# A change to a kernel

A Trainium2 kernel in raw Bass. Each change is traced through the code before it is run; then its result is given, and at the end why.

## The inputs

From the reference program:

~~~python
D_MODEL = 1024
BATCH = 1
SEQ = 256
DEPTH = 2
DA_HEADS = 4
DA_HEAD_DIM = 64
DA_QK_WIDTH = DA_HEADS * 2 * DA_HEAD_DIM
DA_WIDTH = DA_HEADS * 2 * DA_HEAD_DIM
MLA_HEADS = 8
MLA_Q_RANK = 256
MLA_KV_RANK = 128
MLA_NOPE = 64
MLA_ROPE = 32
MLA_V = 64
MLA_QK = MLA_NOPE + MLA_ROPE
MLA_WIDTH = MLA_HEADS * MLA_V
SSM_D_INNER = D_MODEL
SSM_HEAD_DIM = 64
SSM_HEADS = SSM_D_INNER // SSM_HEAD_DIM
SSM_GROUPS = 4
SSM_STATE = 128
SSM_CONV = 4
SSM_CHUNK = 128
SSM_CONV_DIM = SSM_D_INNER + 2 * SSM_GROUPS * SSM_STATE
FFN_DIM = 2816
FFN_CONV = 3
REL_BUCKETS = 32
REL_MAX_DIST = 128
ROPE_THETA = 10000.0
Q_BLOCK = 128
EPS = 1e-6
_IN_SIZES = (DA_QK_WIDTH, DA_QK_WIDTH, DA_WIDTH, MLA_Q_RANK, MLA_KV_RANK, MLA_ROPE,
             SSM_D_INNER, SSM_CONV_DIM, SSM_HEADS, 3 * D_MODEL)
IN_COLS = sum(_IN_SIZES)
_IN_OFFSETS = tuple(int(v) for v in np.cumsum(_IN_SIZES)[:-1])
f32 = jnp.float32
MEM_LEN = 256
HEAD_DIM = 64
N_CONV_GROUPS = 6
CONV_WIDTH = 31
N_Q_HEADS = 6
def setup_inputs(seed=0):
    out = dict(first_inputs(seed))
    for name, value in second_inputs(seed + 1).items():
        if name != "x":
            out[name + "_2"] = value
    return out
def setup_inputs(seed=0):
    import zlib
    import numpy as np
    out = dict(_drawn_inputs(seed))
    spreads = {}
    factors = {'norm_mix': 3.55,
     'norm_ffn': 2.746,
     'da_q_norm': 8.0,
     'da_k_norm': 8.0,
     'da_subln': 7.075,
     'mla_q_a_norm': 8.0,
     'mla_kv_a_norm': 8.0,
     'mla_q_norm': 8.0,
     'mla_k_norm': 8.0,
     'ssm_conv_b': 4.984,
     'ssm_d': 3.295,
     'ssm_norm': 5.755,
     'ffn_conv_b': 3.103,
     'ffn1_norm_2': 5.519,
     'mix_norm_2': 4.972,
     'conv_b_2': 3.063,
     'conv_ln_g_2': 5.706,
     'conv_ln_b_2': 6.28,
     'swa_q_norm_2': 8.0,
     'swa_k_norm_2': 8.0,
     'swa_sinks_2': 36.6,
     'mem_norm_2': 8.0,
     'mem_q_norm_2': 8.0,
     'mem_k_norm_2': 8.0,
     'ffn2_norm_2': 6.052}
    for name, (base, spread) in spreads.items():
        noise = np.random.default_rng([zlib.crc32(name.encode()), seed]).standard_normal(out[name].shape)
        drawn = base * np.exp(spread * noise) if base else spread * noise
        out[name] = __import__('jax').numpy.asarray(drawn.astype(out[name].dtype))
    for name, factor in factors.items():
        out[name] = (out[name] * factor).astype(out[name].dtype)
    return out
~~~

## The kernel

This version passes the check below. Parts that the changes do not touch are left out, as marked.

~~~python
from contextlib import ExitStack
import numpy as np
import concourse.bass as bass
from concourse import mybir
F32 = mybir.dt.float32
I32 = mybir.dt.int32
F32R = mybir.dt.float32r
ALU = mybir.AluOpType
ACT = mybir.ActivationFunctionType
AX = mybir.AxisListType.X
P = 128
T = 256
NC = T // P
D = 1024
KD = D // P
# ... lines 16 to 20 left out
RING = 3
TURN = RING if RING % 2 == 0 else 2 * RING
UNIT = KD * P
SLOT = 3 * UNIT
TPS = 24
def proj(kind, *js):
    return [("proj", kind, j) for j in js]
def attention(units, at):
    steps = [("scores", "", 0), ("scores", "", 1)]
    for u in range(units + 2):
        if u < units:
            steps += [("soft", "", u)]
        if 1 <= u <= units:
            steps += [("prob", "", u - 1)]
        if u < len(at):
            steps += at[u]
        if 1 <= u <= units:
            steps += [("turn", "", u - 1)]
        if u + 2 < units:
            steps += [("scores", "", u + 2)]
        if u >= 2:
            steps += [("values", "", u - 2)]
    return steps
def spread(projs, norms, ropes=(), delay=3):
    after = [[] for _ in projs]
    last = {key: projs.index(("proj", *of)) for key, of in norms}
    for key, _ in norms:
# ... lines 48 to 54 left out
def deal(items, counts):
    items, out = list(items), []
    for n in counts[:-1]:
        out.append(items[:n])
# ... lines 59 to 61 left out
XBC_EARLY = 2
FILL_AT = (1, 1, 2, 1, 1, 1, 1, 2, 1, 1, 2, 1, 1, 1, 1, 3, 0, 0)
# ... lines 64 to 67 left out
       + Z[2 * n + 1]]
AT1 = deal(proj("xbc", *range(XBC_EARLY, 16)) + proj("gate", *range(8)), FILL_AT)
for u, n in ((7, 0), (11, 1)):
    AT1[u] = [("sq", "sub", n)] + AT1[u]
# ... lines 72 to 77 stand in the diff
                   [(("cq", 0), ("cq", 1)), (("ckv", 0), ("ckv", 0))]
                   + [(("q", n), ("qk", 2 * n + 1)) for n in range(2)]
                   + [(("k", n), ("qk", 2 * n + 5)) for n in range(2)]
# ... lines 81 to 99 stand in the diff
        rest, mixed, n = made[BIAS_EARLY:], [], 0
        for s in out:
# ... lines 102 to 115 stand in the diff
BRANCH_A = [[("branch", "brA", k) for k in range(4 * n, 4 * n + 4)] for n in range(2)]
STEPS1B = ([("silu", "", 0)] + GATES[0] + [("dt", "", 0)]
           + [s for n in range(5) for s in [("xt", "", n)] + GATES[1 + n]]
           + [("dt", "", 1)] + [s for g in range(4) for s in [("cb", "", g)] + GATES[6 + g]]
# ... lines 120 to 129 left out
def split_units(steps):
    units = []
# ... lines 132 to 140 left out
    after = {early[u]: [] for u in early}
    for u in range(len(units)):
        at = early[u] if u < AHEAD else ("proj" if units[u - AHEAD][-1][0] == "gate" else "branch", *units[u - AHEAD][-1])
        after[at] = after.get(at, []) + [("wsplit", "", u)]
    for at, step in [(("cb", "", 3), ("ysplit", "", 0)), (("y", "", 2), ("xsplit", "", 0)), (("y", "", 4), ("xsplit", "", 1)),
                     (("y", "", 6), ("xsplit", "", 2)), (("branch", "brB", 3), ("xsplit", "", 3))] \
            + [(("branch", "brC", min(k + 1, KD - 1)), ("msplit", "", k)) for k in range(KD)]:
        after[at] = after.get(at, []) + [step]
# ... lines 149 to 163 left out
STEPS2 = (after_each(spread(PROJ2 + proj("qm", 0), [(("qb", 0), ("q", 2)), (("qa", 0), ("q", 1)), (("mk", 0), ("mk", 1))],
                            [(("qb", 0), ("", 1)), (("qa", 0), ("", 0))], 3),
                     {2: [("conv2", "", 0)], 6: conv(0), 7: conv(1), 8: conv(2), 10: conv(3), 13: conv(4)})
          + [("vt", "v", 0), ("vt", "v", 1)]
          + attention(10, [
              proj("qm", 1) + [("sq", "qm", 0)] + conv(5), proj("mv", 0) + [("sum", "qm", 0), ("rs", "qm", 0)],
              proj("mv", 1) + conv(6), [("vt", "mv", 0), ("vt", "mv", 1)] + conv(7), [], [], [],
# ... lines 171 to 173 left out
def ranges(blocks, first_tile):
    at, t = {}, first_tile
    for kind, j, n in blocks:
        at[kind, j] = (t, t + n)
        t += n
# ... lines 179 to 185 stand in the diff
        before = t1
    return marks
def head_of(u):
    return None if u < 8 and u % 2 == 0 else u // 2 if u < 8 else u - 4
def numbered(steps, *wanted):
    return {s: i for i, s in enumerate(s for s in steps if s[0] in wanted)}
class Plan1:
    def __init__(self, layer):
        self.a = steps1a(layer)
        self.units = split_units(STEPS1B)
        self.b = with_splits(STEPS1B, self.units)
        order = self.a + self.b
        self.mix = [(kind, j, j if step == "pad" else WIDTH.get(kind, 8)) for step, kind, j in order
                    if step in ("proj", "branch", "pad", "ada")]
        self.tiles, self.end = ranges(self.mix, 0)
# ... lines 201 to 210 stand in the diff
TILES2, END2 = ranges(MIX2, NJ * TPS)
MIX2_SLOTS = -(-(END2 - NJ * TPS) // TPS)
SLOTS2 = NJ + MIX2_SLOTS + NJ
USED2 = used_marks(MIX2, TILES2, NJ * TPS, (NJ + MIX2_SLOTS) * TPS)
USED2 = {key: (t1 - NJ * TPS, n) for key, (t1, n) in USED2.items()}
# ... lines 216 to 218 left out
    at, n = {}, 0
    for name, width in fields:
        at[name] = n
# ... lines 222 to 238 left out
def build(nc, A, out):
    ctx = ExitStack()
    with ctx:
        def sb(name, shape, dt=F32):
            return ctx.enter_context(nc.sbuf_tensor(name, shape, dt))
        bank = [ctx.enter_context(nc.psum_tensor(f"bank{i}", [P, 512], F32)) for i in range(8)]
        with nc.sbuf_tensor("ring", [P, RING, SLOT], F32) as ring:
# ... lines 246 to 252 left out
        ones = sb("ones", [P, P])
# ... lines 254 to 261 left out
        cact = sb1("cact", [P, KD, 32])
        mods, acols = sb1("mods", [P, LAYERS, 48]), sb1("acols", [P, LAYERS, 16])
        work = {}
        def open_work(low_views=()):
# ... lines 266 to 268 left out
            with nc.sbuf_tensor(f"work{phases['n']}", [P, SPACE], F32) as work["W"]:
# ... lines 270 to 279 left out
        def cut(n, shape=None):
            a = used["at"]
            used["at"] += n
            assert used["at"] <= SPACE, used["at"]
            v = work["W"][:, a:a + n]
            if shape is None:
                return v
            if len(shape) == 2:
                return v.rearrange("p (a b) -> p a b", a=shape[0])
            return v.rearrange("p (a b c) -> p a b c", a=shape[0], b=shape[1])
        sems = {}
        scope, chain, scope_name = [ctx], {}, {"n": 0, "now": ""}
        def S(name):
            if name not in sems:
                sems[name] = scope[-1].enter_context(nc.semaphore(name + scope_name["now"]))
            return sems[name]
        full = [S(f"slot_full{i}") for i in range(RING)]
# ... lines 297 to 320 left out
        class Engine:
            def __init__(self, eng, name):
                self.e, self.sem, self.name = eng, S(name + "_chain"), name
            def link(self, ins):
                chain[self.name] = chain.get(self.name, 0) + 1
                ins.then_inc(self.sem, 1)
                self.e.wait_ge(self.sem, chain[self.name])
        sum_bank = bank[6]
        def next_squares(act, tag, done):
            for j in range(KD):
                if done is not None:
                    act.wait_ge(*done(j))
                act.activation(h[:, j, :], x[:, j, :], ACT.Square).then_inc(S(tag + "_next_squares"), 1)
            act.wait_ge(S(tag + "_next_squares"), KD)
        def next_sum(pe, tag, j):
            pe.wait_ge(S(tag + "_next_squares"), j + 1)
            pe.matmul(sum_bank[:, 0:T], ones[:, :], h[:, j, :], start=j == 0,
# ... lines 338 to 356 stand in the diff
        def pieces(tiles, base):
            out, t = [], tiles[0]
            while t < tiles[1]:
                end = min(tiles[1], (t // TPS + 1) * TPS)
                out.append((base + t // TPS, t % TPS * P, (end - t) * P, (t - tiles[0]) * P))
                t = end
            return out
        def need(pe, seen, base, t0, t1):
            for g in range(base + t0 // TPS, base + (t1 - 1) // TPS + 1):
                if g not in seen:
                    seen.add(g)
                    pe.wait_ge(full[g % RING], 16 * (g // RING + 1))
        def norm_pe(pe, tag, ps, hbuf=h):
# ... lines 370 to 374 left out
        def norm_act(act, a, tag, ps, src, hbuf=h, rs=rs_x):
# ... lines 376 to 382 left out
        def refine(dve, v, ps, rs, spare, width, read, count):
            dve.scalar_tensor_tensor(spare, ps, width * EPS, rs, ALU.add, ALU.mult).then_inc(read, 1)
# ... lines 385 to 387 left out
        def norm_dve(dve, v, tag, ps, src, weight, dst, last, hbuf=h, rs=rs_x):
            dve.wait_ge(S(tag + "_rs"), 1)
            refine(dve, v, ps[:, 0:T], rs[:, :], hbuf[:, KD - 1, :], D, S(tag + "_read"), 1)
            for j in range(KD):
                dve.scalar_tensor_tensor(dst[:, j, :], src[:, j, :], weight(j), rs[:, :], ALU.mult,
                                         ALU.mult).then_inc(S(tag + last), 1)
# ... lines 394 to 398 left out
        def ffn_pe(pe, tag, conv, final):
            def narrow_pass(j, half, w_, part, start, stop, waits=()):
                for k in range(KD):
                    for name in waits:
                        pe.wait_ge(S(tag + name), k + 1)
                    c0 = half * UNIT + k * P
# ... lines 405 to 407 left out
            def wide_high(j, half, waits=()):
                for k in range(KD):
                    for name in waits:
                        pe.wait_ge(S(tag + name), k + 1)
                    c0 = half * UNIT + k * P
                    pe.matmul(up_out(j, half, False), w_hi[:, j % 2, c0:c0 + P], hh[:, k, :, :], start=k == 0,
                              stop=False)
            def wide_low(j, half):
                for k in range(KD):
                    c0 = half * UNIT + k * P
# ... lines 418 to 452 left out
            def down(j, n, first=False, last=False):
                pe.wait_ge(S(tag + "_down_lo"), n)
                pe.wait_ge(S(tag + "_g_lo"), n)
                for m_ in range(KD):
                    for p_, (w_, g_) in enumerate(((w_hi, g_hi), (w_hi, g_lo), (w_lo, g_hi))):
                        c0 = 2 * UNIT + m_ * P
                        mm = pe.matmul(acc[m_ // 2][:, m_ % 2 * T:m_ % 2 * T + T], w_[:, j % 2, c0:c0 + P],
                                       g_[:, j % 2, :],
                                       start=first and m_ % 2 == 0 and p_ == 0, stop=last and p_ == 2,
                                       skip_group_check=True)
# ... lines 463 to 482 left out
        def ffn_act(act, a, tag, base, conv):
            def one(j, n, w, peel=False, full_n=None):
                first = 2 if peel else 0
# ... lines 486 to 531 left out
        def ffn_dve(dve, tag, base, conv):
            def one(j, n, w, peel=False, more=True):
# ... lines 534 to 548 left out
                else:
                    for half in range(2):
                        dve.wait_ge(S(tag + "_part"), n * 2 + (half - 1))
                        dst = cv[:, j % 2, half, :]
                        dve.tensor_tensor(dst, up_out(j, half, conv)[:, 0:T], dst,
                                          ALU.add).then_inc(S(tag + ("_whole" if half else "_sum_a")), 1)
                    for half in range(2):
                        dve.wait_ge(S(tag + ("_whole" if half else "_sum_a")), n)
                        dst = cv[:, j % 2, half, :]
# ... lines 558 to 578 left out
        def ffn(tag, base, conv, weight, shift, finish, more, load=None, final=None):
# ... lines 580 to 588 left out
            with phase, nc.Block() as block:
                @block.sync
                def _(sp):
# ... lines 592 to 595 left out
                def _(pe):
# ... lines 597 to 601 left out
                def _(act):
# ... lines 603 to 625 left out
                def _(pool):
                    slot = base % RING
                    pool.wait_ge(full[slot], 16 * (base // RING + 1))
                    units = [slice(0, UNIT), slice(UNIT, 2 * UNIT)]
# ... lines 630 to 634 left out
                def _(dve):
# ... lines 636 to 674 left out
                    for j in range(KD):
                        dve.wait_ge(S(tag + "_acc"), j // 2 + 1)
                        dve.scalar_tensor_tensor(x[:, j, :], acc[j // 2][:, j % 2 * T:j % 2 * T + T], finish(j),
                                                 x[:, j, :], ALU.mult, ALU.add).then_inc(S(tag + "_x"), 1)
# ... lines 679 to 692 left out
        def mixer1(layer):
            plan, base = PLANS[layer], BASE1[layer]
            NSEQ, RSEQ, TSEQ, ASEQ, TILES1, USED1 = plan.nseq, plan.rseq, plan.tseq, plan.aseq, plan.tiles, plan.used
# ... lines 696 to 714 left out
            rows = cut(1024, (2, 512))
# ... lines 716 to 719 left out
            assert used["at"] <= gates_at + 24 * T
            used["at"] = keep
            qk, vat, vbt = cut(8 * T, (8, T)), cut(4 * T, (2, 512)), cut(4 * T, (2, 512))
            cq, ckv = cut(2 * T, (2, T)), cut(T)
            qb, kb = cut(8 * T, (8, T)), cut(8 * T, (8, T))
            probs, pt = cut(1152, (3, 384)), cut(768, (2, 384))
# ... lines 726 to 731 stand in the diff
            NORM = {("cq", 0): (slice(0, P), ones[:, :], cq[:, 0:2, :], 256, "qan"),
                    ("ckv", 0): (slice(0, P), ones[:, :], ckv, 128, "kvan")}
            for n in range(2):
                NORM["q", n] = (slice(0, P), C("ones64", P), qk[:, 2 * n:2 * n + 2, :], 64, "qn")
                NORM["k", n] = (slice(0, P), C("ones64", P), qk[:, 2 * n + 4:2 * n + 6, :], 64, "kn")
                NORM["sub", n] = (slice(0, P), ones[:, :], ya[:, 2 * n:2 * n + 2, :], 128, "subln")
            for n in range(4):
                NORM["mq", n] = (R96, ones[R96, 0:96], qb[R96, 2 * n:2 * n + 2, :], 96, "mqn")
                NORM["mk", n] = (R96, ones[R96, 0:96], kb[R96, 2 * n:2 * n + 2, :], 96, "mkn")
                NORM["ssm", n] = (slice(0, P), ones[:, :], xc[:, 2 * n:2 * n + 2, :], 256, "ssm_norm")
            def flat(ap):
                return ap.rearrange("p a t -> p (a t)") if len(ap.shape) == 3 else ap
            def norm_sq_act(act, key):
                n = NSEQ[key]
                parts, _, src, _, _ = NORM[key]
# ... lines 747 to 750 left out
            def norm_sum_pe(pe, key):
                n = NSEQ[key]
                parts, matrix, src, _, name = NORM[key]
                w_ = flat(src).shape[-1]
                row_norm_pe(pe, n, parts, matrix, sqb[parts, n % 2, 0:w_], name in ("qan", "ssm_norm"))
            def norm_rs_act(act, a, key):
                n = NSEQ[key]
                parts, _, src, width, name = NORM[key]
# ... lines 759 to 766 left out
            def norm_apply_dve(dve, v, key):
                n = NSEQ[key]
                parts, _, src, width, name = NORM[key]
# ... lines 770 to 773 left out
                if name in ("qan", "ssm_norm"):
                    for a_ in range(2):
                        col = p1(name, a_) if name == "qan" else p1(name, 2 * key[1] + a_)
                        ins = dve.scalar_tensor_tensor(src[:, a_, :], src[:, a_, :], col, rsb[:, n % 2, 0:T],
                                                       ALU.mult, ALU.mult)
                        ins.then_inc(S("norm_done") if a_ else S("norm_half"), 1)
# ... lines 780 to 784 left out
            order = plan.a + plan.b
# ... lines 786 to 788 left out
            def first_half():
                with nc.Block() as block:
                    @block.sync
                    def _(sp):
                        if layer == 0:
                            sp.dma_start(c_raw, A["c"]).then_inc(S("c_in"), 16)
                            fetch(sp, 0)
                            for n, name in enumerate(("pos1", "pos2")):
# ... lines 797 to 800 left out
                            fetch(sp, 1)
                            fetch(sp, 2)
                            sp.dma_start(x[:, :, :], A["x"]).then_inc(S("x_in"), 16)
                            for g in range(3, RING):
                                fetch(sp, g)
# ... lines 806 to 812 stand in the diff
                            pe.wait_ge(S("pool_set"), 3)
                            pe.wait_ge(S("cact_ready"), 1)
                        steps_pe(pe, plan.a)
                    @block.scalar
                    def _(act):
                        a = Engine(act, "act")
                        if layer == 0:
# ... lines 820 to 822 left out
                            act.activation(cact[:, :, 0], c_sig, ACT.Copy).then_inc(S("cact_ready"), 1)
                        steps_act(act, a, plan.a)
                    @block.gpsimd
                    def _(pool):
                        if layer == 0:
                            pool.memset(ones[:, :], 1.0).then_inc(S("pool_set"), 1)
                            pool.memset(eps[:, :], EPS).then_inc(S("pool_set"), 1)
                            pool.memset(cact[:, :, :], 0.0).then_inc(S("pool_set"), 1)
# ... lines 831 to 836 stand in the diff
            def start_act(act, a):
                if layer == 0:
                    act.preload_act_table_set("natural_log_exp_and_others")
                    act.wait_ge(S("s_next_sum"), KD)
                norm_rs_of(act, a, "m", sum_bank, rs_x)
                if layer == 0:
# ... lines 843 to 848 left out
            def start_dve(dve, v):
                norm_dve(dve, v, "m", sum_bank, x, lambda j: acol[:, j:j + 1], h, "_scaled")
                lam = PAR1["lam"]
                prod = tmp256[:, 0:128]
# ... lines 853 to 855 left out
                dve.tensor_reduce(lamc[:, 0:2], prod.rearrange("p (a b) -> p a b", a=2), AX,
                                  ALU.add).then_inc(S("lam_dots"), 1)
# ... lines 858 to 862 left out
            def trig_dve(dve, v):
# ... lines 864 to 870 left out
                for n, name in enumerate(("invf1", "invf2")):
# ... lines 872 to 889 left out
                    dve.tensor_scalar(turn, turn, -1.0, np.pi / 2, ALU.mult, ALU.add).then_inc(S("angle"), 1)
                v.link(dve.tensor_tensor(reld[:, 4:128], relb[:, 4:128], relb[:, 0:124], ALU.subtract))
                for hd in range(4):
                    dve.tensor_scalar(bias[:, hd, :], C("causal", 384), relb[:, hd:hd + 1], None,
                                      ALU.add).then_inc(S("bias_steps"), 1)
            def bias_dve(dve, b):
# ... lines 896 to 898 left out
                for hd in range(4):
                    dve.wait_ge(S("bias_steps"), 4 * (b - 1) + hd + 1)
                    dve.scalar_tensor_tensor(bias[:, hd, :], hot, reld[:, 4 * b + hd:4 * b + hd + 1],
                                             bias[:, hd, :], ALU.mult, ALU.add).then_inc(S("bias_steps"), 1)
# ... lines 903 to 909 left out
            def ada_pe(pe, pair, k):
                i = ASEQ[pair]
                if k == 0 and i >= 2:
                    pe.wait_ge(S("ada_kept"), i - 1)
                t0, t1 = TILES1[pair, k]
                need(pe, seen, base, t0, t1)
                for r in range(4):
                    t = t0 + 4 * r
                    assert t // TPS == (t + 3) // TPS
                    c0 = t % TPS * P
                    m = pe.matmul(bank[3 + i % 2][32 * r:32 * r + 32, :], cact[:, k, :],
# ... lines 921 to 926 stand in the diff
                eng.wait_ge(S("norm_done"), max(NSEQ[k] for k in keys) + 1)
            units = plan.units
            unit_of = {b: n for n, blocks in enumerate(units) for b in blocks}
            unit_tiles = [(TILES1[blocks[0]][0], TILES1[blocks[-1]][1]) for blocks in units]
            by_pool = lambda n: units[n][0][0] == "gate"
            made = lambda n: len(pieces(unit_tiles[n], base))
# ... lines 933 to 935 left out
            def weights_free(eng, n):
                if n >= AHEAD:
                    eng.wait_ge(S("tiles_used"), USED1[units[n - AHEAD][-1]][0])
            def weights_low(dve, n):
                for i, (g, c0, cols, at) in enumerate(pieces(unit_tiles[n], base)):
                    dve.wait_ge(high_sem(n), high_count(n) + i + 1)
                    dve.tensor_tensor(ring_low[:, g % RING, c0:c0 + cols], ring[:, g % RING, c0:c0 + cols],
                                      w_high[:, n % AHEAD, at:at + cols], ALU.subtract).then_inc(S("w_low"), 1)
            def split_product(pe, b, ps, high, low):
                n, (t0, t1) = unit_of[b], TILES1[b]
                first = b in (("out", 0), ("gate", 8))
# ... lines 947 to 952 left out
                order = [(p_, k) for p_ in range(3) for k in wide] if b != ("out", 0) else \
                    [(p_, k) for k in wide for p_ in range(3)]
                waited = False
                for i, (p_, k) in enumerate(order):
# ... lines 957 to 959 left out
                    if first and p_ < 2:
                        name = ("m_" if b[0] == "out" else "h_") + ("low" if p_ else "high")
                        pe.wait_ge(S(name), k + 1)
                    c0 = (t0 + k - unit_tiles[n][0]) * P
                    g, r0 = (base + (t0 + k) // TPS) % RING, (t0 + k) % TPS * P
                    w_ = ring_low[:, g, r0:r0 + P] if p_ == 2 else w_high[:, n % AHEAD, c0:c0 + P]
                    m = pe.matmul(ps, w_, (low if p_ == 1 else high)[:, k, :], start=i == 0, stop=i == len(order) - 1)
# ... lines 967 to 977 stand in the diff
                        if ASEQ[kind] == 0 and layer == 0:
                            pe.wait_ge(S("con_in"), 16)
                        if i >= 1:
                            pe.wait_ge(S("tp_free"), i)
                        for b_ in range(4):
                            m = pe.transpose(bank[5][:, b_ * P:b_ * P + P], rows[:, ASEQ[kind] % 2, b_ * P:b_ * P + P],
                                             C("ident", P))
                        m.then_inc(S("tp_ready"), 1)
                    elif step in ("proj", "branch"):
                        t0, t1 = TILES1[kind, j]
# ... lines 988 to 998 left out
                        ps = bank[i % 2]
# ... lines 1000 to 1033 left out
                        m.then_inc(S("tiles_used"), USED1[kind, j][1])
# ... lines 1035 to 1044 left out
                    elif step == "vt":
                        i = TSEQ[step, kind, j]
                        pe.wait_ge(S("pj_free"), 1 + (pj_index["va", 3] if kind == "va" else pj_index["uv", 3]))
                        if i >= 1:
                            pe.wait_ge(S("tp_free"), i)
                        src = vaf if kind == "va" else vbf
                        for b_ in range(4):
                            m = pe.transpose(bank[5][:, b_ * P:b_ * P + P], src[:, b_, j * P:j * P + P], C("ident", P))
                        m.then_inc(S("tp_ready"), 1)
                    elif step == "scores":
# ... lines 1055 to 1061 stand in the diff
                        if j < 8:
                            hd, rows_ = j // 2, slice(64 * (j % 2), 64 * (j % 2) + 64)
                            q_, k_ = qk[rows_, hd, :], qk[rows_, 4 + hd, :]
                        else:
# ... lines 1066 to 1069 left out
                    elif step == "turn" and head_of(j) is not None:
                        i = TSEQ[step, kind, j]
                        pe.wait_ge(S("prob_ready"), head_of(j) + 1)
                        pe.wait_ge(S("tp_free"), i)
# ... lines 1074 to 1076 left out
                        m.then_inc(S("tp_ready"), 1)
                    elif step == "values" and head_of(j) is not None:
                        n = head_of(j)
                        pe.wait_ge(S("tp_free"), turned(n) + 1)
# ... lines 1081 to 1091 left out
                        pe.matmul(ov[out_rows, 0:T], v_[0], pt[:, n % 2, 0:T], start=True, stop=False,
                                  skip_group_check=True)
                        pe.matmul(ov[out_rows, P:T], v_[1], pt[:, n % 2, T:T + P], start=False, stop=True,
                                  skip_group_check=True).then_inc(S("pv_done"), 1)
                    elif step == "dt" and j == 1:
                        i = TSEQ[step, kind, j]
                        pe.wait_ge(S("w_ready"), 1)
                        pe.wait_ge(S("tp_free"), i)
# ... lines 1100 to 1102 left out
                        m.then_inc(S("tp_ready"), 1)
                    elif step == "xt":
                        i = TSEQ[step, kind, j]
                        pe.wait_ge(S("tp_free"), i)
                        c, first = (j // 2, 4 * (j % 2)) if j < 4 else (0, 8)
                        pe.wait_ge(S("xc_silu"), (first + 4) // 2)
# ... lines 1109 to 1111 left out
                        m.then_inc(S("tp_ready"), 1)
                    elif step == "cb":
                        if j == 0:
                            pe.wait_ge(S("xc_silu"), 8)
                            pe.wait_ge(S("xw_ready"), 1)
                            pe.wait_ge(S("tp_free"), TSEQ["xt", "", 4] + 1)
# ... lines 1118 to 1135 left out
                    elif step == "y":
# ... lines 1137 to 1143 left out
                        for hh in range(2):
                            r = 2 * j + hh
                            out_rows, cols = slice(64 * hh, 64 * hh + 64), slice(64 * r, 64 * r + 64)
                            M = seg[:, j % 2, hh, :]
                            pe.matmul(ov[out_rows, 0:P], xt[:, 0, cols], M[:, 0:P], start=True, stop=True,
                                      skip_group_check=True)
                            pe.matmul(ov[out_rows, P:T], xt[:, 1, cols], M[:, P:T], start=True, stop=False,
                                      skip_group_check=True)
                            m = pe.matmul(ov[out_rows, P:T], prev[:, r // 4, r % 4 * 64:r % 4 * 64 + 64],
                                          cme[:, j % 2, hh, :], start=False, stop=True, skip_group_check=True)
# ... lines 1154 to 1157 left out
            def steps_act(act, a, steps):
                for step, kind, j in steps:
                    if step == "trig":
                        trig_act(act)
                        act.wait_ge(S("x_in"), 16)
# ... lines 1163 to 1169 stand in the diff
                            act.wait_ge(S("tp_ready"), TSEQ[[s for s in TSEQ if s[0] == "adat"][i - 2]] + 1)
                        act.activation(rows[:, i % 2, :], bank[3 + i % 2][:, :], ACT.Copy).then_inc(S("ada_kept"), 1)
                    elif step == "proj":
                        i = pj_index[kind, j]
                        act.wait_ge(S("tiles_used"), USED1[kind, j][0])
# ... lines 1175 to 1177 left out
                        dst = {"qk": lambda: qk[:, j, :], "va": lambda: vaf[:, j, :], "cq": lambda: cq[:, j, :],
# ... lines 1179 to 1181 left out
                        act.activation(dst[0:m_rows, :], bank[i % 2][0:m_rows, 0:T], ACT.Copy).then_inc(S("pj_free"), 1)
                    elif step == "sq":
                        blocks = {"q": [("qk", 2 * j + 1)], "k": [("qk", 2 * j + 5)], "cq": [("cq", 1)],
                                  "ckv": [("ckv", 0)], "mq": [("uq", 2 * j + 1)], "mk": [("uk", 2 * j + 1)]}
                        if kind in blocks:
                            act.wait_ge(S("pj_free"), pj_index[blocks[kind][0]] + 1)
# ... lines 1188 to 1194 left out
                    elif step == "vt":
                        i = TSEQ[step, kind, j]
                        act.wait_ge(S("tp_ready"), i + 1)
                        act.activation((vat if kind == "va" else vbt)[:, j, :], bank[5][:, :],
                                       ACT.Copy).then_inc(S("tp_free"), 1)
                    elif step == "soft":
                        act.wait_ge(S("max_ready"), j + 1)
                        for c, cols in enumerate((slice(0, 128), slice(128, 384))):
                            ins = act.activation(probs[:, j % 3, cols], probs[:, j % 3, cols], ACT.Exp,
                                                 bias=nm[:, j % 2, c:c + 1], accum_out=sm[:, j % 2, c:c + 1])
                        ins.then_inc(S("exp_done"), 1)
                    elif step == "turn" and head_of(j) is not None:
                        n = head_of(j)
                        act.wait_ge(S("tp_ready"), TSEQ[step, kind, j] + 1)
                        if n >= 2:
                            act.wait_ge(S("pv_done"), n - 1)
                        act.activation(pt[:, n % 2, 0:384], bank[5][:, 0:384], ACT.Copy).then_inc(S("tp_free"), 1)
                    elif step == "values" and head_of(j) is not None:
                        n = head_of(j)
                        if n < 4 or n % 2:
                            o = n if n < 4 else 4 + (n - 4) // 2
                            act.wait_ge(S("pv_done"), n + 1)
                            act.activation((ya if n < 4 else yb)[:, o % 4, :], bank[6 + o % 2][:, 0:T],
                                           ACT.Copy).then_inc(S("ov_free"), 1)
                    elif step == "wsplit" and not by_pool(j):
                        weights_free(act, j)
                        for g, c0, cols, at in pieces(unit_tiles[j], base):
                            act.wait_ge(full[g % RING], 16 * (g // RING + 1))
                            act.activation(w_high[:, j % AHEAD, at:at + cols], ring[:, g % RING, c0:c0 + cols],
                                           ACT.Copy).then_inc(high_sem(j), 1)
                    elif step == "ysplit":
                        for n, src in enumerate((ya, yb)):
                            act.activation(flat(y_high[:, 4 * n:4 * n + 4, :]), flat(src),
                                           ACT.Copy).then_inc(S("y_high"), 1)
                    elif step == "xsplit":
                        norm_ready(act, ("ssm", j))
                        act.activation(flat(xc_high[:, 2 * j:2 * j + 2, :]), flat(xc[:, 2 * j:2 * j + 2, :]),
                                       ACT.Copy).then_inc(S("xc_high"), 1)
# ... lines 1233 to 1259 left out
                    elif step == "dt" or step == "xt":
                        i = TSEQ[step, kind, j]
                        act.wait_ge(S("tp_ready"), i + 1)
                        if step == "dt":
                            ins = act.activation(dcol[:, :], bank[5][:, 0:80], ACT.Copy)
                        elif j < 4:
                            ins = act.activation(xt[:, j // 2, (j % 2) * 512:(j % 2) * 512 + 512], bank[5][:, :], ACT.Copy)
                        else:
                            ins = act.activation(bmt, bank[5][:, :], ACT.Copy)
# ... lines 1269 to 1281 left out
            def steps_dve(dve, v, steps):
                for step, kind, j in steps:
# ... lines 1284 to 1289 left out
                    elif step == "adat":
                        at, pair = ada_of(kind)
# ... lines 1292 to 1300 left out
                        if pair != 1:
                            nw, c0 = (("norm_mix", 8), None, ("norm_ffn", 0))[pair]
# ... lines 1303 to 1306 left out
                    elif step == "proj" and kind == "xbc":
# ... lines 1308 to 1311 left out
                        for k in (2, 1, 0):
                            ins = dve.scalar_tensor_tensor(xc[:, j, :], xh[:, j % 2, k:k + T], w(k), xc[:, j, :],
# ... lines 1314 to 1320 left out
                    elif step == "rope":
# ... lines 1322 to 1325 left out
                        RR = slice(64, 96)
# ... lines 1327 to 1329 left out
                        for a_ in range(2):
                            ins = dve.tensor_tensor(rt[:, a_, :], rot[:, a_, :], sin1[RR, :], ALU.mult)
# ... lines 1332 to 1336 left out
                    elif step == "soft":
# ... lines 1338 to 1341 left out
                        add = bias[:, j // 2, :] if j < 8 else C("causal", 384)
# ... lines 1343 to 1436 left out
                        dve.wait_ge(S("tiles_used"), USED1[kind, j][0])
# ... lines 1438 to 1450 left out
            HR = slice(32, 48)
# ... lines 1452 to 1467 left out
                    stream_loop(sp, base + plan.a_slots, base + plan.slots + RING, S("tiles_used"),
                                TPS * (plan.a_slots - RING + 1), TPS)
# ... lines 1470 to 1512 left out
        def mixer2(layer):
# ... lines 1514 to 1530 left out
            NORM = {"mk": (mk, ["mkn", "mkn"]), "qa": (qk[:, 0:2, :], ["qn", "qn"]),
# ... lines 1532 to 1554 left out
                    stream_loop(sp, base + NJ + RING, base + NJ + MIX2_SLOTS + RING, S("tiles_used"), TPS, TPS)
# ... lines 1556 to 1576 left out
                            m.then_inc(S("tiles_used"), USED2[kind, j][1])
# ... lines 1578 to 1672 left out
                            act.wait_ge(S("tiles_used"), USED2[kind, j][0])
# ... lines 1674 to 1826 left out
                            dve.wait_ge(S("tiles_used"), USED2[kind, j][0])
# ... lines 1828 to 1849 left out
        for layer in range(LAYERS):
# ... lines 1851 to 1869 left out
        for layer in range(LAYERS):
# ... lines 1871 to 1887 left out
def pad_to(w, rows=None, cols=None):
# ... lines 1889 to 1895 left out
        dst[s] = np.stack(flat[s * TPS:(s + 1) * TPS], 1).reshape(P, SLOT)
# ... lines 1897 to 1900 left out
    plan = PLANS[l]
    w = I["w_in"][l]
    cut = np.cumsum([0, 512, 512, 512, 256, 128, 32, 1024, 2048, 16, 3072])
# ... lines 1904 to 1915 left out
    for pair in "m0", "m1", "m2", "n0":
        if (pair, 0) in plan.tiles:
            w_ = I["ada_w"][l + (pair[0] == "n")][:, 2048 * int(pair[1]):2048 * int(pair[1]) + 2048]
            source[pair] = tiles_of(w_).transpose(1, 0, 2, 3)
    tiles = [np.zeros((n, P, P), np.float32) if kind == "" else source[kind][:, j] for kind, j, n in plan.mix]
# ... lines 1921 to 1952 left out
    cut = np.cumsum([0, 384, 384, 384, 128, 128, 256])
    ca, cg, q, k, v, qm = (w[:, a:b] for a, b in zip(cut[:-1], cut[1:]))
    mkv = I["w_mem_kv_2"][l]
    pairs = [h_ for i in range(3) for h_ in (i, 3 + i)]
# ... lines 1957 to 1961 left out
    tiles = (ffn_tiles(I["ffn1_w1_2"][l], I["ffn1_w3_2"][l], I["ffn1_w2_2"][l])
             + [source[kind][:, j] for kind, j, n in MIX2]
             + [np.zeros(((NJ + MIX2_SLOTS) * TPS - END2, P, P), np.float32)]
             + ffn_tiles(I["ffn2_w1_2"][l], I["ffn2_w3_2"][l], I["ffn2_w2_2"][l]))
# ... lines 1966 to 2016 left out
def layout(I):
    I = {k: np.asarray(v) for k, v in I.items()}
    feat = lambda a: np.ascontiguousarray(a.reshape(T, KD, P).transpose(2, 1, 0))
    A = {"x": feat(I["x"][0]), "c": np.ascontiguousarray(I["c"][0].reshape(KD, P).T),
         "rel": np.ascontiguousarray(np.broadcast_to(I["rel_bias"].reshape(1, 128), (P, 128))),
         "con": constants()}
    for n, key in (("pos1", "positions"), ("pos2", "positions_2")):
        A[n] = np.ascontiguousarray(np.broadcast_to(I[key][0][None], (P, T)))
# ... lines 2025 to 2045 left out
~~~

## The check

Each version is built for the chip and then run in the instruction-level simulator with its race detector on. The run must end, and the outputs must be finite and agree with the reference within bounds. A version can fail by a data race, a semaphore race, a deadlock, NaN or inf, wrong values, a read of memory that it has not written, or a refusal by the build. The simulator fills memory that was never written with NaN and refuses most reads of bytes that still belong to an earlier tile.

## Change 1, to the kernel above

~~~diff
--- before.py
+++ after.py
@@ -72,6 +72,11 @@
     AT1[u + 1] = AT1[u + 1] + [("sum", "sub", n), ("rs", "sub", n)]
 def ada(pair, *ks):
     return [("ada", pair, k) for k in ks]
+ADA_EARLY = (13, 9)
+def by_gpsimd(pair):
+    return pair != "m0"
+def column_steps(pair):
+    return [("adas", pair, 0), ("adat", pair, 0)]
 def steps1a(layer):
     early = proj("cq", 0, 1) + proj("ckv", 0) + proj("krdt", 0) + proj("qk", *range(8)) + proj("va", 0, 1)
     steps = spread(early + MLA + proj("xbc", *range(XBC_EARLY)),
@@ -81,19 +86,30 @@
                    + [(("m" + c, n), ("u" + c, 2 * n + 1)) for n in range(4) for c in "qk"],
                    [(("m" + c, n), (c, n)) for n in range(4) for c in "qk"])
     pairs = ["m1", "m2"] + (["n0"] if layer + 1 < LAYERS else [])
-    chunks = [c for pair in pairs for c in [ada(pair, k) for k in range(KD)]]
-    chunks = [c + ([("adat", c[0][1], 0)] if c[0][2] == KD - 1 else []) for c in chunks]
+    chunks = [("ada", pair, k) for pair in pairs for k in range(KD)]
+    early_chunks = ADA_EARLY[layer]
     total = sum(WIDTH.get(s[1], 8) for s in steps if s[0] == "proj")
-    out, t, given = [], 0, 0
+    out, t, given, due = [], 0, 0, []
     for s in steps:
         out.append(s)
         if s[0] == "proj":
             t += WIDTH.get(s[1], 8)
+            if due and t >= due[0][0]:
+                out += column_steps(due.pop(0)[1])
             if t % 4 == 0:
-                while given < -(-len(chunks) * t // total):
-                    out += chunks[given]
+                while given < -(-early_chunks * t // total):
+                    out.append(chunks[given])
                     given += 1
-    assert given == len(chunks)
+                    if given % KD == 0:
+                        due.append((t + 24, chunks[given - 1][1]))
+    assert given == early_chunks
+    for _, pair in due:
+        out += column_steps(pair)
+    units = [list(at) for at in AT1]
+    for u, c in enumerate(chunks[given:]):
+        units[u].append(c)
+        if c[2] == KD - 1:
+            units[u + 2] = column_steps(c[1]) + units[u + 2]
     if layer == 0:
         made = [("bias", "", b) for b in range(1, BUCKETS)]
         now, out = made[:BIAS_EARLY], out
@@ -102,14 +118,15 @@
             mixed.append(s)
             if s[0] in ("proj", "ada"):
                 n += 1
-                if n > 6 and n % 2 == 0 and rest:
+                if n > 4 and n % 2 == 0 and rest:
                     mixed.append(rest.pop(0))
         assert not rest
         out = ada("m0", *range(KD)) + [("trig", "", 0)] + now + [("adat", "m0", 0), ("start", "", 0)] + mixed
     else:
         out = [("start", "", 0)] + out
     return (out + [("pad", "", 4), ("vt", "va", 0), ("vt", "va", 1), ("vt", "vb", 0), ("vt", "vb", 1)]
-            + attention(16, AT1))
+            + attention(16, units))
+NOT_PE = ("", "m1", "m2", "n0")
 BUCKETS = 32
 BIAS_EARLY = 4
 GATES = deal(proj("gate", *range(8, 24)), GATES_AT)
@@ -179,7 +196,7 @@
     return at, t
 def used_marks(blocks, tiles, first_tile, end):
     marks, before = {}, first_tile
-    real = [b for b in blocks if b[0] != ""]
+    real = [b for b in blocks if b[0] not in NOT_PE]
     for kind, j, n in real:
         t1 = tiles[kind, j][1] if (kind, j, n) != real[-1] else end
         marks[kind, j] = (t1, t1 - before)
@@ -201,10 +218,13 @@
         self.slots = -(-self.end // TPS)
         self.used = used_marks(self.mix, self.tiles, 0, self.slots * TPS)
         self.a_slots = max(self.tiles[kind, j][1] for step, kind, j in self.a if step in ("proj", "ada")) // TPS + RING
+        self.chunks = [s[1:] for s in order if s[0] == "ada" and by_gpsimd(s[1])]
+        firsts = [self.tiles[c][0] // TPS for c in self.chunks] + [self.a_slots]
+        self.pool_first, self.pool_done = firsts[0], [b - a for a, b in zip(firsts, firsts[1:])]
         self.nseq = {s[1:]: i for s, i in numbered(order, "sq").items()}
         self.rseq = {s[1:]: i for s, i in numbered(order, "rope").items()}
         self.aseq = {s[1]: i for s, i in numbered(order, "adat").items()}
-        turns = [s for s in order if s[0] in ("adat", "vt", "xt") or s == ("dt", "", 1)
+        turns = [s for s in order if s[0] in ("adas", "adat", "vt", "xt") or s == ("dt", "", 1)
                  or s[0] == "turn" and head_of(s[2]) is not None]
         self.tseq = {s: i for i, s in enumerate(turns)}
 PLANS = [Plan1(l) for l in range(LAYERS)]
@@ -338,19 +358,19 @@
                       stop=j == KD - 1).then_inc(S(tag + "_next_sum"), 1)
         def fetch(sp, g):
             sp.dma_start(ring[:, g % RING, :], A["w"][g]).then_inc(full[g % RING], 16)
-        def stream_loop(sp, first, last, sem, value, step, also=None):
+        def stream_loop(sp, first, last, sem, value, step, also=None, of=RING):
             rounds = (last - first) // RING
             with sp.Fori(0, rounds) as i:
                 for u in range(RING):
                     sp.wait_ge(sem, i * (RING * step) + (value + u * step))
                     if also is not None:
-                        sp.wait_ge(also, i * (RING * step) + (value + u * step))
+                        sp.wait_ge(also, i * RING + (u + first - of + 1))
                     sp.dma_start(ring[:, (first + u) % RING, :], A["w"][bass.ds(i * RING + (first + u), 1)]
                                  ).then_inc(full[(first + u) % RING], 16)
             for g in range(first + rounds * RING, last):
                 sp.wait_ge(sem, value + (g - first) * step)
                 if also is not None:
-                    sp.wait_ge(also, value + (g - first) * step)
+                    sp.wait_ge(also, g - of + 1)
                 fetch(sp, g)
         def tile(t, base):
             return ring[:, (base + t // TPS) % RING, t % TPS * P:t % TPS * P + P]
@@ -726,6 +746,7 @@
             xh = cut(2 * (T + 3), (2, T + 3))
             nm, sm, rc = cut(4, (2, 2)), cut(4, (2, 2)), cut(4, (2, 2))
             ropet, tmp256 = cut(512), cut(T)
+            ada_acc = cut(2 * 2048, (2, 2048))
             def p1(name, j=0, parts=slice(0, P)):
                 return par[parts, PAR1[name] + j:PAR1[name] + j + 1]
             R96 = slice(0, 96)
@@ -806,7 +827,8 @@
                             for n in range(2):
                                 sp.dma_start(pars[n][:, 0:NPAR1], A["par1"][n]).then_inc(S("params_in"), 16)
                         clear_stale(sp)
-                        stream_loop(sp, base + RING, base + plan.a_slots, S("tiles_used"), TPS, TPS)
+                        stream_loop(sp, base + RING, base + plan.a_slots, S("tiles_used"), TPS, TPS, S("pool_slots"),
+                                    base + RING)
                     @block.tensor
                     def _(pe):
                         if layer == 0:
@@ -831,6 +853,16 @@
                             pool.wait_ge(S("pool_set"), 3)
                         pool.memset(xh[:, :, 0:3], 0.0).then_inc(S("halo_zero"), 1)
                         pool.wait_ge(S("halo_zero"), 1)
+                        pool.nop().then_inc(S("pool_slots"), plan.pool_first)
+                        if layer == 0:
+                            pool.wait_ge(S("cact_ready"), 1)
+                        for (pair, k), done in zip(plan.chunks, plan.pool_done):
+                            chunk_pool(pool, pair, k)
+                            pool.wait_ge(S("ada_steps"), chunk_steps[pair, k] + len(pieces(TILES1[pair, k], base)))
+                            if done:
+                                pool.nop().then_inc(S("pool_slots"), done)
+                            if k == KD - 1:
+                                pool.nop().then_inc(S("ada_made"), 1)
                     @block.vector
                     def _(dve):
                         steps_dve(dve, Engine(dve, "dve"), plan.a)
@@ -921,6 +953,24 @@
                                   ring[:, (base + t // TPS) % RING, c0:c0 + 4 * P], start=k == 0, stop=k == KD - 1,
                                   skip_group_check=True)
                 m.then_inc(S("tiles_used"), USED1[pair, k][1])
+            gp_index = lambda pair: ASEQ[pair] - (layer == 0)
+            def chunk_pool(pool, pair, k):
+                n, ps = gp_index(pair), pieces(TILES1[pair, k], base)
+                if k == 0 and n >= 2:
+                    pool.wait_ge(S("tp_ready"), TSEQ["adas", gp_pairs[n - 2], 0] + 1)
+                if k:
+                    pool.wait_ge(S("ada_steps"), chunk_steps[pair, k])
+                for g, c0, cols, at in ps:
+                    pool.wait_ge(full[g % RING], 16 * (g // RING + 1))
+                    dst = ada_acc[:, n % 2, at:at + cols]
+                    if k == 0:
+                        ins = pool.tensor_scalar(dst, ring[:, g % RING, c0:c0 + cols], cact[:, k, 0:1], None, ALU.mult)
+                    else:
+                        ins = pool.scalar_tensor_tensor(dst, ring[:, g % RING, c0:c0 + cols], cact[:, k, 0:1], dst,
+                                                        ALU.mult, ALU.add)
+                    ins.then_inc(S("ada_steps"), 1)
+            gp_pairs = [pair for pair, k in plan.chunks if k == 0]
+            chunk_steps = dict(zip(plan.chunks, np.cumsum([0] + [len(pieces(TILES1[c], base)) for c in plan.chunks]).tolist()))
             def ada_of(pair):
                 return (layer + (pair[0] == "n")), int(pair[1])
             def norm_ready(eng, *keys):
@@ -967,11 +1017,23 @@
                 m.then_inc(S("tiles_used"), USED1[b][1])
             def steps_pe(pe, steps):
                 for step, kind, j in steps:
+                    if step == "ada" and by_gpsimd(kind):
+                        continue
                     if step == "ada":
                         if (kind, j) == ("m0", 6):
                             for k in range(KD):
                                 next_sum(pe, "s", k)
                         ada_pe(pe, kind, j)
+                    elif step == "adas":
+                        i, n = TSEQ[step, kind, j], gp_index(kind)
+                        pe.wait_ge(S("ada_made"), n + 1)
+                        if i >= 1:
+                            pe.wait_ge(S("tp_free"), i)
+                        for r in range(4):
+                            m = pe.matmul(bank[5][32 * r:32 * r + 32, :], ones[:, 0:32],
+                                          ada_acc[:, n % 2, 512 * r:512 * r + 512], start=True, stop=True,
+                                          skip_group_check=True)
+                        m.then_inc(S("tp_ready"), 1)
                     elif step == "adat":
                         i = TSEQ[step, kind, j]
                         pe.wait_ge(S("ada_kept"), ASEQ[kind] + 1)
@@ -1055,7 +1117,8 @@
                         if j >= 2:
                             pe.wait_ge(S("pre_done"), j - 1)
                         if j == 0:
-                            pe.wait_ge(S("ada_kept"), len(ASEQ))
+                            if layer == 0:
+                                pe.wait_ge(S("ada_kept"), 1)
                             norm_ready(pe, ("q", 0), ("q", 1), ("k", 0), ("k", 1))
                         if j == 8:
                             pe.wait_ge(S("rope_done"), 8)
@@ -1163,7 +1226,13 @@
                         next_squares(act, "s", None)
                     elif step == "start":
                         start_act(act, a)
-                    elif step == "adat":
+                    elif step == "adas":
+                        i, n = ASEQ[kind], TSEQ[step, kind, j]
+                        act.wait_ge(S("tp_ready"), n + 1)
+                        act.activation(rows[:, i % 2, :], bank[5][:, :], ACT.Copy).then_inc(S("tp_free"), 1)
+                        act.wait_ge(S("tp_free"), n + 1)
+                        act.nop().then_inc(S("ada_kept"), 1)
+                    elif step == "adat" and not by_gpsimd(kind):
                         i = ASEQ[kind]
                         act.wait_ge(S("tiles_used"), USED1[kind, KD - 1][0])
                         if i >= 2:
~~~

### Trace

1. Hunks in order.
 - Generator: `ADA_EARLY`, `by_gpsimd`, `column_steps`; `steps1a` places 13 (layer 0) or 9 (layer 1) chunks early and the rest in attention units, with `adas`+`adat` later.
 - Bias dealing starts at `n > 4`.
 - `used_marks` omits m1, m2, n0.
 - `Plan1`: `chunks`, `pool_first`, `pool_done`, and `adas` among the turns.
 - `stream_loop`: `also` now counts slots.
 - `ada_acc`: 4096 floats per partition.
 - SP adds a wait on `pool_slots`.
 - Pool runs chunks; semaphores `ada_steps`, `pool_slots`, `ada_made`.
 - PE `adas` uses bank 5; the scores wait shrinks; ACT gets `adas`.

2. Generator, layer 0. There are 24 chunks, 13 of them early: m1 0..7 and m2 0..4. The rest go by `units[u].append(c)`: m2 5,6,7 at u=0,1,2, with columns at units[4]; n0 0..7 at u=3..10, columns at units[12]. `FILL_AT` has 18 entries, so all indices exist. Layer 1: m1 0..7 and m2 0 early; m2 1..7 at u=0..6, columns at units[8]. `deal` builds separate lists and `units` copies them.

3. Is `assert not rest` still met? There are 31 bias steps and 4 are early, leaving 27; one pops at each even n from 6, so n must reach 58. Early projections: 2+1+1+8+2 = 14, and xbc 2. `MLA` is left out, but later uses require uq 8, uk 8, uv 4 and va 2,3: 22. The names `Z[2 * n + 1]`, together with w_in's 1024-wide z columns, suggest 8 z blocks as well. That gives 46 projections, and 46+13 = 59, so n = 6..58 pops exactly 27. Without z the count would be 51 and the assert would fire. The shift to `n > 4` fits the first reading exactly; the deciding list is unprinted.

4. `used_marks`. A PE block's mark runs from the previous PE block's end, so tiles of pool chunks are credited to the next PE block. Does that free a slot the pool is still reading? SP also waits `also`: slot g needs `g - of + 1` with `of = base + RING`, that is, slot g-RING passed by the pool. For the first looped slot this is 1, for the fourth 4 (i=1, u=0: 3+1). Closed by that second wait.

5. Pool accounting. `firsts` are the first slots of the chunks, ending with `a_slots`. After chunk c, the pool adds the distance to the next chunk's first slot, so only slots wholly before the next chunk are released. Layer 0: m0 occupies 128 tiles, so `pool_first` is at least 5. The final total is `a_slots`, above the largest wait, a_slots-RING. Each increment after a chunk follows `wait_ge(S("ada_steps"), chunk_steps + pieces)`, so the nop trails completed instructions. That matters, since the Trainium skill's PSUM page says a nop's increment alone is no completion signal.

6. Layer 1: chunk 0 follows the 8-tile `cq 0` if the projections keep their order, because ceil(9*8/total) = 1. Its first slot is then 0 and `pool.nop().then_inc(S("pool_slots"), 0)` adds nothing. Arithmetically right; the Trainium skill does not say whether a zero increment encodes. This remains a small open risk.

7. Pool arithmetic. `tensor_scalar` for k=0 writes acc, later k run `scalar_tensor_tensor` in place. Operands are all SBUF, and the scalar `cact[:, k, 0:1]` is [P,1] fp32. Could core order bite? Each core handles its own partitions in every instruction, and `wait_ge(S("ada_steps"), chunk_steps[pair, k])` orders the chunks anyway. `cact` is covered by `cact_ready` after the pool's own memset. The pool waits `full` per piece, so data is landed.

8. Reuse of `ada_acc`: only n0 has n=2, and it waits `tp_ready` of m1's `adas`, whose last matmul carries the increment. PE matmuls complete in order, so all four reads are over.

9. `adas` on PE. Four matmuls put the partition sum into quadrants 32r of bank 5, columns 512r..512r+511 of acc. The chunk is 16 tiles = 2048 columns, the same order as m0's `t0 + 4 * r`. Formerly one row per quadrant was nonzero; now all 32 are equal. The DVE column pick is left out; a pick of columns 32r gives the same value. Each start clears only its own bank and quadrants, and nothing accumulates.

10. Turn chain. PE waits `tp_free >= i`, ACT waits `tp_ready >= n+1`, copies to `rows[i % 2]`, increments `tp_free`, waits it and bumps `ada_kept`. PE's `adat` waits `ada_kept` at ASEQ+1. Can a stale `tp_free` satisfy n+1? Turn n+1 cannot start until n+1 turns are freed, so no. `rows` reuse at i=2: turn n lies after `adat` i-2 on PE, so its `tp_ready` covers those transposes.

11. Banks 3 and 4: only m0 now writes bank 3, and `ada_kept >= 1` in layer 0 covers its copy before scores. Layer 1 has no such writer.

12. Deadlock? PE at n0's `adas` has already posted the marks of unit 11's projection. The last n0 chunk's slot s needs slot s-3 free on both counters; PE's mark is past that chunk's tiles, and the pool has passed every earlier chunk. ACT is behind PE, not before it in the cycle. For early m1, at least 24 projection tiles lie between. The chain closes.

13. Lifetimes. `rows` is cut before `assert used["at"] <= gates_at + 24 * T`, so it appears to lie within the gates' span, and now lives to unit 12 while gates 0..7 are produced in attention. Whether it begins above those eight gates is in left-out lines; undecided. `ada_acc` is a fresh cut of 16 KiB with `SPACE` unprinted, checked by the assert.

14. Other callers of `stream_loop`: the printed mixer calls pass no `also`; the feed-forward call is left out. A caller there with a nonzero base would wait too high under the new formula, but nothing printed shows one.

15. Weighing: no printed line shows a fault. The riskiest new access is the pool reading ring slots, closed by `also` with `full`; the unseen items are space, `rows` and the zero increment. The forecast is a pass, with a build refusal the likeliest alternative.

Verdict before the run: it passes the check (chance of passing: 72 in 100).

### Result

The version was refused by the build.

~~~text
ValueError: I-1457: Engine Pool is invalid for TensorScalarPtr instruction. Must be DVE. A scalar_tensor_tensor runs only on the Vector engine (DVE), and the compiler refuses the program. Use nc.vector.scalar_tensor_tensor
  line 1532, in mixer1: first_half()
  line 847, in first_half: @block.gpsimd
  line 860, in _: chunk_pool(pool, pair, k)
  line 969, in chunk_pool: ins = pool.scalar_tensor_tensor(dst, ring[:, g % RING, c0:c0 + cols], cact[:, k, 0:1], dst,
~~~

## Trying a fix

The build refuses `pool.scalar_tensor_tensor` in `chunk_pool`: I-1457 says that Engine Pool is invalid for TensorScalarPtr here and that a `scalar_tensor_tensor` runs only on the Vector engine. The change introduced this call for every chunk with k above 0. Chunk m1 0 was built first, and its `pool.tensor_scalar` with the same `cact` scalar raised nothing, so step 7 of the trace checked data and order but missed the engine rule. A repair that keeps the work on Pool can do it as a product and then a sum, and has to order the two. The product can overwrite the chunk's own piece in `ring`: PE skips these chunks, and `pool_slots` lets SP refill a slot only after `ada_steps` is complete. A separate buffer would need more of `SPACE`. Each piece with k above 0 now makes two increments, so `chunk_steps` and the wait in `first_half` must both count two. No other printed Pool line uses this call.

~~~diff
--- before.py
+++ after.py
@@ -859,5 +859,5 @@
                         for (pair, k), done in zip(plan.chunks, plan.pool_done):
                             chunk_pool(pool, pair, k)
-                            pool.wait_ge(S("ada_steps"), chunk_steps[pair, k] + len(pieces(TILES1[pair, k], base)))
+                            pool.wait_ge(S("ada_steps"), chunk_steps[pair, k] + chunk_work((pair, k)))
                             if done:
                                 pool.nop().then_inc(S("pool_slots"), done)
@@ -961,5 +961,5 @@
                 if k:
                     pool.wait_ge(S("ada_steps"), chunk_steps[pair, k])
-                for g, c0, cols, at in ps:
+                for i, (g, c0, cols, at) in enumerate(ps):
                     pool.wait_ge(full[g % RING], 16 * (g // RING + 1))
                     dst = ada_acc[:, n % 2, at:at + cols]
@@ -967,9 +967,12 @@
                         ins = pool.tensor_scalar(dst, ring[:, g % RING, c0:c0 + cols], cact[:, k, 0:1], None, ALU.mult)
                     else:
-                        ins = pool.scalar_tensor_tensor(dst, ring[:, g % RING, c0:c0 + cols], cact[:, k, 0:1], dst,
-                                                        ALU.mult, ALU.add)
+                        part = ring[:, g % RING, c0:c0 + cols]
+                        pool.tensor_scalar(part, part, cact[:, k, 0:1], None, ALU.mult).then_inc(S("ada_steps"), 1)
+                        pool.wait_ge(S("ada_steps"), chunk_steps[pair, k] + 2 * i + 1)
+                        ins = pool.tensor_tensor(dst, part, dst, ALU.add)
                     ins.then_inc(S("ada_steps"), 1)
             gp_pairs = [pair for pair, k in plan.chunks if k == 0]
-            chunk_steps = dict(zip(plan.chunks, np.cumsum([0] + [len(pieces(TILES1[c], base)) for c in plan.chunks]).tolist()))
+            chunk_work = lambda c: len(pieces(TILES1[c], base)) * (2 if c[1] else 1)
+            chunk_steps = dict(zip(plan.chunks, np.cumsum([0] + [chunk_work(c) for c in plan.chunks]).tolist()))
             def ada_of(pair):
                 return (layer + (pair[0] == "n")), int(pair[1])
~~~

Both replacement operations are elementwise on SBUF, and the `tensor_scalar` form already got past the builder for k=0. The wait for 2 * i + 1 counts every earlier increment of the chunk and the product itself. New is a Pool write into `ring`, which `full` orders after the load and `pool_slots` before the refill. No space is added. The refusal may have hidden faults: the zero increment of `pool_slots` in layer 1, the lifetime of `rows`, or the bound on `SPACE`. Chance of passing: 72 in 100.

The patched version stopped with an error in the simulator.

~~~text
AssertionError: I-6967 :  PL EventSemaphore wait:S[halo_zero_2]>=1  update:S[pool_slots_2]+=0 changes semaphore pool_slots_2 (id: 211) by zero: no wait can observe that update
~~~

### A second try, on top of the first

The run shows that the first fault is gone: `pool.scalar_tensor_tensor` is no longer refused, and the simulator now stops at a fault which that refusal hid. I-6967 names a Pool EventSemaphore that waits for `halo_zero_2` at 1 and adds 0 to `pool_slots_2`. That is `pool.nop().then_inc(S("pool_slots"), plan.pool_first)`, which stands directly after the wait on `halo_zero`. Step 6 of the trace did the arithmetic: in layer 1 the first chunk follows the 8 tiles of `cq` 0, so it starts at tile 8, 8 // 24 is 0 and `pool_first` is 0. The change added this line without a guard, though it guards the later increments with `if done:`. The repair is the same guard on `plan.pool_first`. The sum stays right, because the entries of `pool_done` then reach `a_slots` alone. The only other computed increment of `pool_slots` is guarded already.

~~~diff
--- before.py
+++ after.py
@@ -854,5 +854,6 @@
                         pool.memset(xh[:, :, 0:3], 0.0).then_inc(S("halo_zero"), 1)
                         pool.wait_ge(S("halo_zero"), 1)
-                        pool.nop().then_inc(S("pool_slots"), plan.pool_first)
+                        if plan.pool_first:
+                            pool.nop().then_inc(S("pool_slots"), plan.pool_first)
                         if layer == 0:
                             pool.wait_ge(S("cact_ready"), 1)
~~~

With the guard, layer 1 issues no nop that adds zero, and layer 0 keeps its nonzero increment. No wait changes, since an addition of zero released nothing, and `pool.wait_ge(S("halo_zero"), 1)` still stands before the chunks. The run stopped at this nop in layer 1, so a race on `rows` or in the ring, or wrong values, may still show later. The build got through both layers, so the space total held. Chance of passing: 80 in 100.

The patched version passed the check.

The run confirms the split product and sum together with the guard. The split alone was run in the first try and stopped at the addition of zero; the guard alone was not run, and the patched version was not run on a chip. The split cures the refusal. The guard drops an instruction whose update changed nothing, so for that second fault it only meets the check. Given up are the fused step and the unmodified ring pieces. "it starts at tile 8" rests on left-out lines of `spread`; the zero proves slot 0. The idle half of `ada_acc`, with a wait on its `adas`, might hold the product without more of `SPACE`.

## Why change 1 failed

The deciding rule comes from the build's message: the fused `scalar_tensor_tensor` belongs to the Vector engine. Before the change the printed Pool compute calls were `memset` only, and the m1, m2 and n0 chunks were matmuls on PE, so no printed line issued a fused operation on Pool. The refusal comes while `first_half` is traced; no schedule or value plays a part.

The second fault has its own rule: a semaphore update has to change the semaphore, since no wait can observe an addition of zero. A computed increment that can be zero therefore needs a guard. The change wrote `if done:` for the later ones and left the first one bare.

On a chip. The build refuses this version, so no program exists and nothing reaches a chip.

The trace in hindsight. Step 7 went wrong. It named the instruction, "later k run `scalar_tensor_tensor` in place", and then checked only memory, scalar shape and ordering: "Operands are all SBUF". That Pool may issue the operation at all was assumed. Step 15's "no printed line shows a fault" was false for the same reason, and the forecast of a pass rested on it.

The printed code gave a signal. Every other printed `scalar_tensor_tensor`, in `refine`, `norm_dve`, `norm_apply_dve`, `bias_dve`, the `xbc` convolution and the feed-forward finish, is called on `dve`. The Trainium skill's GPSIMD page names `memset`, `tensor_copy`, `tensor_tensor` and `iota` among that engine's work.

Step 6 found the second fault's place and value, but left it as "a small open risk". The first try's run settled it against the change, and that try's forecast had named it without a guard. The patched version's pass bears out the assert of step 3, and the space and `rows` that step 13 left open held in the check.

To carry over. When a change moves arithmetic to another engine, check for each new call that this engine accepts that very operation, before checking operands and order. A fused `scalar_tensor_tensor` is accepted on the Vector engine only. Guard a computed semaphore increment wherever its count can be zero.
